# A change to a kernel

A Trainium2 kernel in raw Bass. Each change is traced through the code before it is run; then its result is given, and at the end why.

## The inputs

From the reference program:

~~~python
D_MODEL = 1024
BATCH = 1
SEQ = 1024
DEPTH = 2
DEC_BATCH = 8
DEC_SEQ = 4
PAST_LEN = 2048
PAGE_SIZE = 128
N_A_LAYERS = DEPTH // 2
N_B_LAYERS = DEPTH - N_A_LAYERS
SSM_GROUP = 16
SSM_GROUPS = D_MODEL // SSM_GROUP
SSM_STATE = 64
DT_MIN = 1e-3
DT_MAX = 1e-1
HEAD_DIM = 64
HEADS_PER_BRANCH = D_MODEL // HEAD_DIM
KV_HEADS_PER_BRANCH = 4
Q_PER_KV = HEADS_PER_BRANCH // KV_HEADS_PER_BRANCH
BRANCHES = ((128, 1), (512, 4), (2048, 16))
N_BRANCH = len(BRANCHES)
Q_WIDTH = N_BRANCH * HEADS_PER_BRANCH * HEAD_DIM
KV_WIDTH = N_BRANCH * 2 * KV_HEADS_PER_BRANCH * HEAD_DIM
ATTN_OUT = HEADS_PER_BRANCH * HEAD_DIM
D_FF = 4 * D_MODEL
ROPE_THETA = 10000.0
NORM_EPS = 1e-6
MAX_Q_BLOCK = 128
kernel_name = "yoco_s5_dilated_swa_decode_step"
~~~

The reference program's inputs, by name, type and shape:

~~~text
x_prompt: float32 [1, 1024, 1024]
x_sample: float32 [8, 4, 1024]
cache_kv_w128: float32 [8, 128, 2, 4, 64]
cache_kv_w512: float32 [8, 512, 2, 4, 64]
cache_kv_w2048: float32 [8, 2048, 2, 4, 64]
state_ssm_re: float32 [1, 8, 64, 64]
state_ssm_im: float32 [1, 8, 64, 64]
norm_mix: float32 [2, 1024]
norm_ffn: float32 [2, 1024]
ssm_a_re: float32 [1, 64, 64]
ssm_a_im: float32 [1, 64, 64]
ssm_log_dt: float32 [1, 64]
ssm_b_re: float32 [1, 64, 64, 16]
ssm_b_im: float32 [1, 64, 64, 16]
ssm_c_re: float32 [1, 64, 16, 64]
ssm_c_im: float32 [1, 64, 16, 64]
ssm_d: float32 [1, 1024]
w_glu: float32 [1, 1024, 2048]
kv_norm: float32 [1024]
w_kv: float32 [1024, 1536]
w_q: float32 [1, 1024, 3072]
w_o: float32 [1, 1024, 1024]
w_up: float32 [2, 1024, 4096]
w_down: float32 [2, 4096, 1024]
final_norm: float32 [1024]
~~~

## The kernel

This version passes the check below. Parts that the changes do not touch are left out, as marked.

~~~python
import concourse.bass as bass
from concourse import mybir
from contextlib import ExitStack
F32 = mybir.dt.float32
F32R = mybir.dt.float32r
ACT = mybir.ActivationFunctionType
ALU = mybir.AluOpType
AX = mybir.AxisListType
D = 1024
SEQ = 1024
NS, TS = 8, 4
NSMP = NS * TS
NT = SEQ + NSMP
KT = D // 128
TG, TW = 3, NT // 3
G, PST, GC = 64, 64, 16
NQ = G // 2
L = 8
NCH = SEQ // L
UC = NCH + NS
# ... lines 21 to 28 left out
RS_AT = H_AT + KT * NT * 4
TMP_AT = RS_AT + NT * 4
SMALL_AT = TMP_AT + 2 * NT * 4
XH_AT = SMALL_AT + 4096
XL_AT = XH_AT + KT * NT * 4
HIDH_AT = XL_AT + KT * NT * 4
# ... lines 35 to 44 left out
class Chain:
    def __init__(self, eng, sem, n=0):
        self.eng, self.sem, self.n = eng, sem, n
    def __call__(self, ins):
        self.n += 1
        ins.then_inc(self.sem, 1)
        self.eng.wait_ge(self.sem, self.n)
# ... lines 52 to 56 left out
class Mem:
# ... lines 58 to 61 left out
        self.ps = ctx.enter_context(nc.psum_tensor("PS", [128, 8, 512], F32))
        self.h = self.at("H", [128, KT, NT], F32, H_AT)
        self.rs = self.at("RS", [128, NT], F32, RS_AT)
        self.tmp = self.at("TMP", [128, 2, NT], F32, TMP_AT)
# ... lines 66 to 69 left out
        self.xh = self.at("XH", [128, KT, NT], F32R, XH_AT)
        self.xl = self.at("XL", [128, KT, NT], F32R, XL_AT)
# ... lines 72 to 76 left out
    def at(self, name, shape, dt, offset):
        return self.nc.alloc_sbuf_tensor_at(name, shape, dt, offset=self.base + offset)
    def dram(self, name, shape):
        return self.nc.dram_tensor(name, shape, F32).ap()
class Ahead:
    def __init__(self, nc, m, sig, loads, gain=None):
# ... lines 83 to 86 left out
        for slot, dst, src in self.loads:
            sp.dma_start(dst, src).then_inc(self.w_in[slot], 16)
    def hi(self, act):
        for s in range(2):
            act.wait_ge(self.w_in[s], self.per_slot)
            raw, wh = self.m.raw[:, s, :], self.m.wh[:, s, :]
            if self.gain is None:
                self.nc.scalar.activation(wh, raw, ACT.Copy).then_inc(self.w_hi, 1)
                continue
            for k in range(KT):
                c = slice(256 * k, 256 * k + 256)
                ins = self.nc.scalar.activation(wh[:, c], raw[:, c], ACT.Copy, scale=self.m.gain[:, self.gain, k:k + 1])
            ins.then_inc(self.w_hi, 1)
    def lo(self, dve):
        for s in range(2):
            dve.wait_ge(self.w_hi, s + 1)
            raw, wh, wl = self.m.raw[:, s, :], self.m.wh[:, s, :], self.m.wl[:, s, :]
            if self.gain is None:
                self.nc.vector.tensor_tensor(wl, raw, f32(wh), ALU.subtract).then_inc(self.w_lo, 1)
                continue
            for k in range(KT):
                c = slice(256 * k, 256 * k + 256)
                ins = self.nc.vector.scalar_tensor_tensor(out=wl[:, c], in0=raw[:, c], scalar=self.m.gain[:, self.gain, k:k + 1],
                                                          in1=f32(wh[:, c]), op0=ALU.mult, op1=ALU.subtract)
            ins.then_inc(self.w_lo, 1)
G_MIX0, G_MIX1, G_FFN0, G_FFN1, G_KV, G_FIN, G_SKIP = range(7)
def f32(ap):
    return ap.bitcast(F32)
def load_phase(nc, m, a):
    with ExitStack() as ctx:
        sig = Signals(m, "load")
# ... lines 118 to 121 left out
        block = ctx.enter_context(nc.Block())
# ... lines 123 to 125 left out
        def _(sp):
            xp = a["x_prompt"][0].rearrange("(t p) d -> p t d", p=128)
            sp.dma_start(m.ident[:], a["c_ident"]).then_inc(c_in, 16)
            for i in range(2):
                sp.dma_start(xt[:, 4 * i:4 * i + 4, :], xp[:, 4 * i:4 * i + 4, :]).then_inc(x_in[i], 16)
            sp.dma_start(xt[0:NSMP, 8, :], a["x_sample"].rearrange("n t d -> (n t) d")).then_inc(x_in[2], 16)
# ... lines 132 to 146 left out
        def _(dve):
            nc.vector.memset(m.eps[:], EPS)
            nc.vector.memset(m.tmp[:, 0, 0:128], 1.0).then_inc(ones_set, 1)
            dve.wait_ge(ones_set, 1)
            nc.vector.tensor_copy(m.ones[:], m.tmp[:, 0, 0:128])
            for u in range(0, 18, 2):
                t, half = u // 2, u % 2
                dve.wait_ge(turned, u + 1)
                n = nrow(t)
                nc.vector.tensor_copy(m.h[:, 4 * half:4 * half + 4, 128 * t:128 * t + n],
                                      m.ps[:, u % 8, :].rearrange("p (k c) -> p k c", k=4)[:, :, 0:n]).then_inc(kept, 1)
            dve.wait_ge(turned, 19)
            nc.vector.tensor_copy(m.gain[:].rearrange("p a k -> p (a k)"), m.ps[:, 2, 0:56])
# ... lines 160 to 176 left out
def norm_steps(nc, m, ahead=None):
    if m.norm_signals is None:
        sig = Signals(m, "norm")
        m.norm_signals = [sig(n) for n in ("squared", "sq_hi", "sq_lo", "summed", "mean", "root", "rs_step")]
    squared, sq_hi, sq_lo, summed, mean, root, rs_step = m.norm_signals
    now = m.norms
    at = KT * now
# ... lines 184 to 220 left out
        step = Chain(dve, rs_step, 4 * now)
# ... lines 222 to 228 left out
        sig = Signals(m, "split")
        m.split_signals = [sig(n) for n in ("scaled", "x_hi", "x_lo")]
    scaled, x_hi, x_lo = m.split_signals
    at = KT * m.splits
# ... lines 233 to 262 left out
def product(nc, m, bank, wh, wl, xh, xl, kn, sem, ready=None):
# ... lines 264 to 279 left out
def mlp_phase(nc, m, phase, gain, w_up, w_down):
# ... lines 281 to 283 left out
    with ExitStack() as ctx:
        sig = Signals(m, phase)
        ahead = Ahead(nc, m, sig, [(j, m.raw[:, j, :].rearrange("p (k n) -> p k n", k=KT),
# ... lines 287 to 290 left out
        block = ctx.enter_context(nc.Block())
        USED = (2, 4, 8, 12)
        def load(sp, c, j):
            raw = m.raw[:, j % 2, :]
            if j < 2:
                src = up_v[:, :, bass.ds(c * 512 + 256 * j, 256)]
                dst = raw.rearrange("p (k n) -> p k n", k=KT)
            else:
                src = down_v[:, bass.ds(c * 4, 4), 512 * (j - 2):512 * (j - 1)]
# ... lines 300 to 302 left out
        def _(sp):
            ahead.load(sp)
            def body(c):
                for j in range(4):
                    if isinstance(c, int) and c == NC_ - 1 and j >= 2:
                        continue
                    sp.wait_ge(w_lo, 4 * c + j + 1)
                    load(sp, c + (j + 2) // 4, (j + 2) % 4)
            peeled(sp, NC_, body)
# ... lines 312 to 405 left out
def mix_blocks(w, b, gated):
    wv = w.rearrange("(k p) n -> p k n", p=128)
# ... lines 408 to 411 left out
    sig = Signals(m, phase)
# ... lines 413 to 415 left out
def mix_product_phase(nc, m, phase, w, gated, ahead):
    NB = KT if gated else KT // 2
    with ExitStack() as ctx:
        sig = Signals(m, phase)
# ... lines 420 to 424 left out
        block = ctx.enter_context(nc.Block())
# ... lines 426 to 429 left out
        def last(c):
# ... lines 431 to 438 left out
        def _(sp):
            def body(c):
                for s in range(2):
                    if not last(c):
                        sp.wait_ge(w_lo, 2 * c + s + 1)
                        load(sp, 2 * c + s + 2, s)
            loop(sp, body)
        @block.scalar
        def _(act):
            def split_hi(b2, s):
                act.wait_ge(w_in[s], per_load * b2 + per_load)
                nc.scalar.activation(m.wh[:, s, :], m.raw[:, s, :], ACT.Copy).then_inc(w_hi, 1)
            def body(c):
                for s in range(2):
                    if gated:
# ... lines 454 to 456 left out
                        nc.scalar.activation(cols3(m.tmp[:, 0, :]), banks(m, 0), ACT.Sigmoid).then_inc(gate, 1)
# ... lines 458 to 462 left out
        def _(dve):
            def split_lo(n, s):
                dve.wait_ge(w_hi, n + 1)
                nc.vector.tensor_tensor(m.wl[:, s, :], m.raw[:, s, :], f32(m.wh[:, s, :]),
                                        ALU.subtract).then_inc(w_lo, 1)
            def body(c):
                for s in range(2):
                    if gated:
# ... lines 471 to 478 left out
                        nc.vector.tensor_tensor(hv, hv, m.tmp[:, 1, :], ALU.add).then_inc(added, 1)
                    else:
                        for i in range(2):
                            dve.wait_ge(done, 4 * c + 2 * s + i + 1)
                            hv = m.h[:, bass.ds(4 * c + 2 * s + i, 1), :].rearrange("p a (t n) -> p (a t) n", t=TG)
                            nc.vector.tensor_tensor(hv, banks(m, i), hv, ALU.add).then_inc(added, 1)
# ... lines 485 to 488 left out
        def _(pe):
            def body(c):
                first = isinstance(c, int) and c == 0
                for s in range(2):
                    pe.wait_ge(w_lo, 2 * c + s + 1)
                    wh, wl = m.wh[:, s, :], m.wl[:, s, :]
                    for i in range(2):
# ... lines 496 to 501 left out
                                pe.wait_ge(gated_out, 2 * c + s)
                        o = 128 * i
                        product(nc, m, 3 * i, lambda k: wh[:, 256 * k + o:256 * k + o + 128],
                                lambda k: wl[:, 256 * k + o:256 * k + o + 128], m.xh, m.xl, KT, done)
# ... lines 506 to 519 stand in the diff
PI_MAX = 3.1415925
class S5Mem:
# ... lines 522 to 528 stand in the diff
        self.ups = at("UPS", [128, 2, L, UC], F32, STG_AT)
        self.et = at("ET", [128, 4, 2, L, GC], F32, STG_AT)
        self.ksb = at("KSB", [32, 2, 8, 128], F32, STG_AT)
# ... lines 532 to 541 stand in the diff
        self.ldt = at("LDT", [NQ, 2], F32, XS_AT + 13824)
        self.h0r = at("H0R", [128, 2, 2, 128], F32, XS_AT + 13888)
        self.scr = at("SCR", [128, 32, NQ], F32, XS_AT + 15936)
        self.bblk = at("BBLK", [128, NQ, 2, 32], F32, TMP_AT)
        self.ud = m.dram("U_SCRATCH", (D, L, UC))
        self.yd = m.dram("Y_SCRATCH", (D, L, UC))
# ... lines 548 to 550 left out
def by_step(ap):
    return ap.rearrange("p (n t) -> p t n", t=TS)
def s5_norm_phase(nc, m, s, a):
# ... lines 554 to 560 stand in the diff
            pe_part(pe)
        @block.scalar
        def _(act):
            act_part(act)
        @block.vector
        def _(dve):
            nc.vector.memset(s.ups[:, :, 0:TS, NCH:UC], 0.0)
# ... lines 568 to 574 stand in the diff
                nc.vector.scalar_tensor_tensor(out=s.ups[:, k % 2, TS:L, NCH:UC], in0=by_step(m.h[:, k, SEQ:NT]),
                                               scalar=g, in1=by_step(m.rs[:, SEQ:NT]), op0=ALU.mult,
                                               op1=ALU.mult).then_inc(u_made, 1)
        @block.sync
# ... lines 579 to 592 stand in the diff
                pool.dma_start(s.braw[:, i], a["ssm_b_" + n][0].rearrange("(q r) p c -> (r p) q c", r=2)).then_inc(p_in, 16)
                cv = a["ssm_c_" + n][0].rearrange("(b g) c p -> (g c) b p", g=8)
                for r in range(2):
                    pool.dma_start(s.cst[:, i, :, r, :], cv).then_inc(p_in, 16)
                pool.dma_start(s.arow[:, i, :], a["ssm_a_" + n][0].rearrange("(q r) p -> q (r p)", r=2)).then_inc(p_in, 16)
                hv = a["state_ssm_" + n][0].rearrange("n (q r) p -> (n q) (r p)", r=2)
                for j in range(2):
# ... lines 600 to 619 stand in the diff
            shape = list(v.shape)
            shape[axis] = n
            return v.to_broadcast(shape)
        @block.tensor
        def _(pe):
# ... lines 625 to 630 left out
            mm.then_inc(par_t, 1)
            for i in range(2):
                for b in range(8):
# ... lines 634 to 639 stand in the diff
                    pe.wait_ge(e_kept, ch)
                for q in range(4):
                    for i in range(2):
# ... lines 643 to 657 stand in the diff
                    if b >= 2 and half == 0:
                        pe.wait_ge(k_kept, b - 1)
                    for j in range(4):
                        q = 8 * b + 4 * half + j
                        for i in range(2):
                            mm = nc.tensor.matmul(ps[0:32, 4 + 2 * (b % 2) + half, 128 * j:128 * j + 128], s.bblk[:, q, i, :],
# ... lines 664 to 669 stand in the diff
            for q in range(NQ):
                if q >= 4:
                    pe.wait_ge(y_kept0 if q % 2 == 0 else y_kept1, (q - 4) // 2 + 1)
                for r in range(2):
                    bank = 2 * (q % 4) + r
                    half = slice(64 * r, 64 * r + 64)
# ... lines 676 to 685 stand in the diff
            pe.wait_ge(y_kept1, 16)
            for i in range(2):
                nc.tensor.transpose(ps[0:NQ, 0, 128 * i:128 * i + 128], xfin[:, i, :], m.ident[:])
# ... lines 689 to 691 left out
            mm.then_inc(st_t, 1)
        @block.scalar
        def _(act):
            act.wait_ge(step_v, 1)
            nc.scalar.activation(S(3), S(2), ACT.Exp).then_inc(act_v, 1)
            act.wait_ge(step_v, 2)
            nc.scalar.activation(S(5), S(4), ACT.Exp).then_inc(act_v, 1)
# ... lines 699 to 714 stand in the diff
                    act.wait_ge(k_out, 16 * (b - 1))
                nc.scalar.activation(s.ksb[:, b % 2].rearrange("p q n -> p (q n)"),
                                     ps[0:32, 4 + 2 * (b % 2):6 + 2 * (b % 2), :].rearrange("p b n -> p (b n)"),
                                     ACT.Copy).then_inc(k_kept, 1)
            for q in range(1, NQ, 2):
                act.wait_ge(y_done, q + 1)
                nc.scalar.activation(s.u2[:, 2 * q:2 * q + 2, :], ps[:, 2 * (q % 4):2 * (q % 4) + 2, 0:UC],
                                     ACT.Copy).then_inc(y_kept1, 1)
        @block.vector
        def _(dve):
            nc.vector.tensor_copy(s.arow[:, 2, :].rearrange("q (r p) -> q r p", r=2), bc(s.ldt[:], 2, PST)).then_inc(dt_row, 1)
# ... lines 726 to 737 left out
            src = S(6)
            for part in PI_PARTS:
                step(nc.vector.scalar_tensor_tensor(out=S(7), in0=S(10), scalar=-part, in1=src, op0=ALU.mult, op1=ALU.add))
                src = S(7)
# ... lines 742 to 755 left out
            step(nc.vector.tensor_tensor(S(13), S(13), S(14), ALU.add))
            step(nc.vector.tensor_tensor(S(13), S(13), S(12), ALU.mult))
            step(nc.vector.tensor_tensor(S(14), li, ar, ALU.mult))
# ... lines 759 to 766 stand in the diff
            for i, (x, y, op) in enumerate(((0, 1, ALU.subtract), (1, 0, ALU.add))):
                nc.vector.tensor_tensor(qa, s.braw[:, x], zr, ALU.mult)
                step(nc.vector.tensor_tensor(qb, s.braw[:, y], zi, ALU.mult))
                step(nc.vector.tensor_tensor(s.bb[:, i], qa, qb, op))
            for r in range(2):
                half = slice(64 * r, 64 * r + 64)
                last = nc.vector.tensor_copy(s.bblk[half, :, :, 16 * r:16 * r + 16], s.bb[half].rearrange("p i q c -> p q i c"))
# ... lines 774 to 782 left out
            dve.wait_ge(par_t, 2)
            for i in range(2):
                for r in range(2):
# ... lines 786 to 792 stand in the diff
                    dve.wait_ge(et_turned, ch)
                pwr = [bc(s.pw[:, i, 7::-1, qs].rearrange("p t q -> p q t"), 3, GC) for i in range(2)]
                bv = [bc(s.bb[:, i, qs, :], 2, L) for i in range(2)]
                for i, (x, y, op) in enumerate(((0, 1, ALU.subtract), (1, 0, ALU.add))):
                    nc.vector.tensor_tensor(v3(pa, 4, L, GC), pwr[0], bv[x], ALU.mult)
                    step(nc.vector.tensor_tensor(v3(pb, 4, L, GC), pwr[1], bv[y], ALU.mult))
                    ins = nc.vector.tensor_tensor(s.et[:, :, i], v3(pa, 4, L, GC), v3(pb, 4, L, GC), op)
                    if i == 0:
# ... lines 801 to 836 stand in the diff
                last = nc.vector.tensor_tensor(sv[j], s.h0[:, x], lam4[y], ALU.mult)
            step(last)
            step(nc.vector.tensor_tensor(sv[0], sv[0], sv[1], ALU.subtract))
            step(nc.vector.tensor_tensor(sv[2], sv[2], sv[3], ALU.add))
            nc.vector.tensor_tensor(s.sx[:, 0], s.sx[:, 0], sv[0], ALU.add)
            nc.vector.tensor_tensor(s.sx[:, 1], s.sx[:, 1], sv[2], ALU.add).then_inc(scanned, 1)
            for q in range(0, NQ, 2):
                dve.wait_ge(y_done, q + 1)
                nc.vector.tensor_copy(s.u2[:, 2 * q:2 * q + 2, :], ps[:, 2 * (q % 4):2 * (q % 4) + 2, 0:UC]).then_inc(y_kept0, 1)
# ... lines 846 to 853 stand in the diff
                    sp.wait_ge(k_out, 16 * b)
                sp.dma_start(s.kd[:, 8 * b:8 * b + 8, :], s.ksb[:, b % 2]).then_inc(k_out, 16)
            sp.wait_ge(k_out, 64)
            sp.wait_ge(t_zero, 1)
            tv = s.t[:].rearrange("p (q r) n -> p q r n", r=2)
            for t in range(L):
                for r in range(2):
# ... lines 861 to 898 stand in the diff
                                               in1=s.yp[:, k].rearrange("p t j -> p j t"),
                                               op0=ALU.mult, op1=ALU.add)
                nc.vector.scalar_tensor_tensor(out=t[:, SEQ:NT].rearrange("p (n t) -> p n t", t=TS),
                                               in0=t[:, SEQ:NT].rearrange("p (n t) -> p n t", t=TS), scalar=d,
# ... lines 903 to 927 stand in the diff
        at = m.at
        self.ssb = at("SSB", [128, 3, 4, 256], F32, H_AT)
        self.raw2 = at("RAW2", [128, 2048], F32, H_AT)
# ... lines 931 to 943 left out
        self.qs = at("QS", [128, 3, 8, NSMP], F32, TOP_AT + 3840)
# ... lines 945 to 976 left out
    act_part, pe_part, dve_part, _ = norm_split(nc, m, None, ahead)
    with ExitStack() as ctx:
        spilled = Signals(m, "at")("spilled")
        block = ctx.enter_context(nc.Block())
        @block.sync
        def _(sp):
            ahead.load(sp)
            sp.dma_start(s.hd, m.h[:]).then_inc(spilled, 16)
            sp.wait_ge(spilled, 16)
        @block.tensor
        def _(pe):
            pe_part(pe)
        @block.scalar
        def _(act):
            act_part(act)
        @block.vector
        def _(dve):
            dve_part(dve)
def attention_phase(nc, m, s, a, outs, ahead):
    ps = m.ps
# ... lines 997 to 1008 left out
    with ExitStack() as ctx:
        sig = Signals(m, "at")
# ... lines 1011 to 1013 left out
        scores, maxed, ttr, expd, p_turned, p_kept0, p_kept1, pv, o_kept = (sig(n) for n in (
            "scores", "maxed", "ttr", "expd", "p_turned", "p_kept0", "p_kept1", "pv", "o_kept"))
        k_st, o_st, v_st, vs_st = [sig("k_st0"), sig("k_st1")], [sig(f"o_st{i}") for i in range(RO)], sig("v_st"), sig("vs_st")
        block = ctx.enter_context(nc.Block())
# ... lines 1018 to 1023 left out
        def _(pool):
            pool.dma_start(s.mask[:], a["c_mask"]).then_inc(mask_in, 16)
            for w in range(18):
# ... lines 1027 to 1038 left out
                src = wkv[:, :, 512 * b + 256 * h:512 * b + 256 * h + 256] if st == 0 else \
# ... lines 1040 to 1074 left out
        def _(act):
            def split_hi(w):
# ... lines 1077 to 1081 left out
                for k in range(KT):
                    ins = nc.scalar.activation(wh[:, k, :], raw_view(w)[:, k, :], ACT.Copy, scale=m.gain[:, g, k:k + 1])
                ins.then_inc(w_hi, 1)
            def keep_turned(b, st, t):
                p = PJ * b + 9 * st + t
                act.wait_ge(turn, p + 1)
                src = ps[:, 4 + p % 2, :]
# ... lines 1089 to 1097 left out
            def exps(u, b, t, gl):
# ... lines 1099 to 1102 left out
                for r in range(4):
                    c = 4 * gl + r
                    ins = nc.scalar.activation(s.p[:, u % 2, r, 0:w], s.ssb[:, u % 3, r, 0:w], ACT.Exp, scale=0.125,
# ... lines 1106 to 1139 left out
        def _(dve):
            count = [0]
            def split_lo(w):
# ... lines 1143 to 1145 left out
                for k in range(KT):
                    ins = nc.vector.scalar_tensor_tensor(out=wl[:, k, :], in0=raw_view(w)[:, k, :], scalar=m.gain[:, g, k:k + 1],
# ... lines 1148 to 1307 left out
def sample_phase(nc, m, s, a):
    ps = m.ps
    with ExitStack() as ctx:
        sig = Signals(m, "sm")
# ... lines 1312 to 1314 left out
        p_turned, kept_p, pv, out_kept = (sig(n) for n in ("p_turned", "kept_p", "pv", "out_kept"))
# ... lines 1316 to 1323 left out
        block = ctx.enter_context(nc.Block())
# ... lines 1325 to 1371 left out
        def _(dve):
            nc.vector.memset(qb[:], 0.0).then_inc(qb_zero, 1)
            dve.wait_ge(qb_zero, 1)
            for pair in range(2):
                for kl in range(2):
                    for r in range(2):
                        h0 = 8 * pair + 4 * kl + r
                        q0 = 4 * pair + 2 * kl
                        for b in range(3):
                            ins = nc.vector.tensor_copy(qb[64 * kl:64 * kl + 64, b, pair, :, h0:h0 + 3:2],
# ... lines 1382 to 1398 left out
            for pair in range(2):
                for kl in range(2):
                    for r in range(2):
                        h0 = 4 * pair + 2 * kl
                        src = pv_v[64 * kl:64 * kl + 64, pair, :, 4 * kl + r:4 * kl + r + 3:2]
# ... lines 1404 to 1467 left out
def combine_phase(nc, m, s, ahead):
    ps = m.ps
    with ExitStack() as ctx:
        sig = Signals(m, "co")
        o_in, h_in, step_s, ex, exd, summed, turned, x_hi, x_lo = (sig(n) for n in (
# ... lines 1473 to 1477 left out
        block = ctx.enter_context(nc.Block())
# ... lines 1479 to 1493 left out
        def _(act):
            for t in range(NTT):
                act.wait_ge(ex, t + 1)
                nc.scalar.activation(cc[:, t % 2, 5:8, :], cc[:, t % 2, 2:5, :], ACT.Exp).then_inc(exd, 1)
                act.wait_ge(turned, t + 1)
                b = 2 * (t % 2)
                nc.scalar.activation(m.xh[:, :, 128 * t:128 * t + 128], ps[:, b:b + 2, :].rearrange("p b (k n) -> p (b k) n", k=4),
                                     ACT.Copy).then_inc(x_hi, 1)
                if t == NTT - 2:
                    ahead.hi(act)
            nc.scalar.activation(m.xh[:, :, SEQ:NT], s.at_s[:], ACT.Copy).then_inc(x_hi, 1)
# ... lines 1505 to 1536 left out
        def _(pe):
            for t in range(NTT):
                pe.wait_ge(summed, t + 1)
                if t >= 2:
                    pe.wait_ge(x_lo, t - 1)
                for k in range(KT):
                    mm = nc.tensor.transpose(ps[:, 2 * (t % 2) + k // 4, 128 * (k % 4):128 * (k % 4) + 128],
                                             o3[:, t % 2, 0, 128 * k:128 * k + 128], m.ident[:])
                mm.then_inc(turned, 1)
def final_phase(nc, m, outs):
    ps = m.ps
    with ExitStack() as ctx:
        sig = Signals(m, "fin")
        act_part, pe_part, dve_part, _ = norm_steps(nc, m)
        scaled, turned, kept0, kept1 = (sig(n) for n in ("scaled", "turned", "kept0", "kept1"))
        y_out = [sig("y_out0"), sig("y_out1")]
        yf = m.at("YF", [128, KT, NT], F32, XH_AT)
        yr = m.at("YR", [128, 2, D], F32, XL_AT)
        block = ctx.enter_context(nc.Block())
# ... lines 1556 to 1558 left out
        def _(pe):
            pe_part(pe)
            pe.wait_ge(scaled, KT)
            for t in range(9):
                n = rows(t)
                if t >= 2:
                    pe.wait_ge(kept0, t - 1)
                    pe.wait_ge(kept1, t - 1)
                for k in range(KT):
                    mm = nc.tensor.transpose(ps[0:n, 4 + 2 * (t % 2) + k // 4, 128 * (k % 4):128 * (k % 4) + 128],
                                             yf[:, k, 128 * t:128 * t + n], m.ident[:])
                mm.then_inc(turned, 1)
        @block.scalar
        def _(act):
            act_part(act)
            for t in range(9):
                n = rows(t)
                act.wait_ge(turned, t + 1)
                if t >= 2:
                    act.wait_ge(y_out[t % 2], 16 * (t // 2))
                nc.scalar.activation(yr[0:n, t % 2, 0:512], ps[0:n, 4 + 2 * (t % 2), :], ACT.Copy).then_inc(kept0, 1)
        @block.vector
        def _(dve):
            dve_part(dve)
            for k in range(KT):
                nc.vector.scalar_tensor_tensor(out=yf[:, k, :], in0=m.h[:, k, :], scalar=m.gain[:, G_FIN, k:k + 1],
                                               in1=m.rs[:], op0=ALU.mult, op1=ALU.mult).then_inc(scaled, 1)
            for t in range(9):
                n = rows(t)
                dve.wait_ge(turned, t + 1)
                if t >= 2:
                    dve.wait_ge(y_out[t % 2], 16 * (t // 2))
                nc.vector.tensor_copy(yr[0:n, t % 2, 512:1024], ps[0:n, 5 + 2 * (t % 2), :]).then_inc(kept1, 1)
        @block.sync
        def _(sp):
            for t in range(9):
                n = rows(t)
                sp.wait_ge(kept0, t + 1)
                sp.wait_ge(kept1, t + 1)
                dst = outs[0][0, 128 * t:128 * t + 128, :] if t < NTT else outs[1].rearrange("n t d -> (n t) d")
                sp.dma_start(dst, yr[0:n, t % 2, :]).then_inc(y_out[t % 2], 16)
            sp.wait_ge(y_out[0], 16 * 5)
            sp.wait_ge(y_out[1], 16 * 4)
def program(nc, a, outs):
    with ExitStack() as ctx:
# ... lines 1604 to 1611 stand in the diff
        mlp_phase(nc, m, "mlp0", G_FFN0, a["w_up"][0], a["w_down"][0])
        kv = attention_ahead(nc, m, a)
        attention_norm_phase(nc, m, at, kv)
# ... lines 1615 to 1621 left out
_SHAPES = [(1, SEQ, D), (NS, TS, D)] + [(1, min(w, SEQ), 2, NKV, HD) for w, _ in BR] + [(NS, TS, 2, NKV, HD)] * 3 \
    + [(1, 1, G, PST)] * 2 + [(1, NS, G, PST)] * 2
def _constants(np):
# ... lines 1625 to 1628 left out
    for b, (_, dil) in enumerate(BR):
# ... lines 1630 to 1647 left out
    nn, tt = np.arange(32) // TS, np.arange(32) % TS
# ... lines 1649 to 1657 left out
def kernel(**inputs):
# ... lines 1659 to 1665 left out
    outs = [nc.dram_tensor(f"out_{i}", s, F32, kind="ExternalOutput").ap() for i, s in enumerate(_SHAPES)]
# ... lines 1667 to 1669 left out
~~~

## The check

Each version is built for the chip and then run in the instruction-level simulator with its race detector on. The run must end, and the outputs must be finite and agree with the reference within bounds. A version can fail by a data race, a semaphore race, a deadlock, NaN or inf, wrong values, a read of memory that it has not written, or a refusal by the build. The simulator fills memory that was never written with NaN and refuses most reads of bytes that still belong to an earlier tile.

## Change 1, to the kernel above

~~~diff
--- before.py
+++ after.py
@@ -506,14 +506,15 @@
             loop(pe, body)
 U2_AT = XH_AT
 XS_AT = U2_AT + G * UC * 4
-T_AT = XS_AT + (NCH + 1) * 2 * NQ * 4
+T_AT = XS_AT + UC * 2 * NQ * 4
 W_AT = T_AT + G * 128 * 4
 STG_AT = W_AT + NQ * 2 * 144 * 4
 PW_AT = STG_AT + 2 * L * UC * 4
 CRI_AT = PW_AT + 2 * 9 * NQ * 4
 BB_AT = CRI_AT + 2 * NQ * GC * 4
-H0_AT = BB_AT + 2 * NQ * GC * 4
-SX_AT = H0_AT + 2 * NS * NQ * 4
+LAM_AT = BB_AT + 2 * NQ * GC * 4
+SX_AT = LAM_AT + 4 * NQ * 4
+YPS_AT = SX_AT + 2 * NS * NQ * 4
 TWO_PI_INV = 0.15915494309189535
 MAGIC = 12582912.0
 PI_PARTS = (6.28125, 0.0019340515136718750, 1.2556659146e-06)
@@ -522,7 +523,7 @@
     def __init__(self, m):
         at = m.at
         self.u2 = at("U2", [128, G, UC], F32, U2_AT)
-        self.xs = at("XS", [128, NCH + 1, 2, NQ], F32, XS_AT)
+        self.xs = at("XS", [128, UC, 2, NQ], F32, XS_AT)
         self.e = at("E", [128, NQ, 2, 128], F32, T_AT)
         self.t = at("T", [128, G, 128], F32, T_AT)
         self.w = at("W", [128, NQ, 2, 9, GC], F32, W_AT)
@@ -532,10 +533,13 @@
         self.pw = at("PW", [128, 2, 9, NQ], F32, PW_AT)
         self.cri = at("CRI", [128, 2, NQ, GC], F32, CRI_AT)
         self.bb = at("BB", [128, 2, NQ, GC], F32, BB_AT)
-        self.h0 = at("H0", [128, 2, NS, NQ], F32, H0_AT)
+        self.h0 = at("H0", [128, 2, NS, NQ], F32, SMALL_AT + 1808)
+        self.lam = at("LAM", [128, 2, 2, NQ], F32, LAM_AT)
+        self.wt = at("WT", [128, 4, 9, GC], F32, STG_AT + 4096)
+        self.ncr = at("NCR", [128, NQ, GC], F32, STG_AT + 4096 + 2304)
         self.sx = at("SX", [128, 2, NS, NQ], F32, SX_AT)
-        self.yp = at("YP", [128, KT, L, NCH], F32, HIDH_AT)
-        self.yps = at("YPS", [128, KT, TS, NS], F32, HIDH_AT + KT * SEQ * 4)
+        self.yp = at("YP", [128, KT, L, NCH], F32, T_AT)
+        self.yps = at("YPS", [128, KT, TS, NS], F32, YPS_AT)
         self.braw = at("BRAW", [128, 2, NQ, GC], F32, XS_AT)
         self.cst = at("CST", [128, 2, 8, 2, PST], F32, XS_AT + 4096)
         self.arow = at("AROW", [NQ, 3, 128], F32, XS_AT + 12288)
@@ -554,7 +558,8 @@
     with ExitStack() as ctx:
         sig = Signals(m, "u")
         act_part, pe_part, dve_part, _ = norm_steps(nc, m)
-        zeroed, u_made, u_out, u_in, p_in = sig("zeroed"), sig("u_made"), sig("u_out"), sig("u_in"), sig("p_in")
+        u_made, p_in = sig("u_made"), sig("p_in")
+        u_out = [sig("u_out0"), sig("u_out1")]
         block = ctx.enter_context(nc.Block())
         @block.tensor
         def _(pe):
@@ -568,7 +573,7 @@
             dve_part(dve)
             for k in range(KT):
                 if k >= 2:
-                    dve.wait_ge(u_out, 16 * (k - 1))
+                    dve.wait_ge(u_out[k % 2], 16 * (k // 2))
                 g = m.gain[:, G_MIX0, k:k + 1]
                 nc.vector.scalar_tensor_tensor(out=s.ups[:, k % 2, :, 0:NCH], in0=by_chunk(m.h[:, k, 0:SEQ]), scalar=g,
                                                in1=by_chunk(m.rs[:, 0:SEQ]), op0=ALU.mult, op1=ALU.mult).then_inc(u_made, 1)
@@ -579,14 +584,9 @@
         def _(sp):
             for k in range(KT):
                 sp.wait_ge(u_made, 2 * k + 2)
-                if k:
-                    sp.wait_ge(u_out, 16 * k)
-                sp.dma_start(s.ud[128 * k:128 * k + 128], s.ups[:, k % 2]).then_inc(u_out, 16)
-            sp.wait_ge(u_out, 16 * KT)
-            src = s.ud.rearrange("(g c) t n -> c t g n", c=GC)
-            for t in range(L):
-                sp.dma_start(s.u2[GC * t:GC * t + GC, :, :], src[:, t]).then_inc(u_in, 16)
-            sp.wait_ge(u_in, 16 * L)
+                if k >= 2:
+                    sp.wait_ge(u_out[k % 2], 16 * (k // 2))
+                sp.dma_start(s.ud[128 * k:128 * k + 128], s.ups[:, k % 2]).then_inc(u_out[k % 2], 16)
         @block.gpsimd
         def _(pool):
             for i, n in enumerate(("re", "im")):
@@ -600,20 +600,23 @@
                     pool.dma_start(s.h0r[:, i, j, :], hv[128 * j:128 * j + 128, :]).then_inc(p_in, 16)
             pool.dma_start(s.ldt[:], a["ssm_log_dt"][0].rearrange("(q r) -> q r", r=2)).then_inc(p_in, 16)
             pool.wait_ge(p_in, 16 * 13)
-def s5_phase(nc, m, s, outs):
+    return u_out
+def s5_phase(nc, m, s, outs, u_out):
     ps = m.ps
     with ExitStack() as ctx:
         sig = Signals(m, "s5")
         dt_row, par_t, par_v, act_v, step_v = sig("dt_row"), sig("par_t"), sig("par_v"), sig("act_v"), sig("step_v")
         bb_ready, w_ready, et_ready, et_turned, e_kept = (sig(n) for n in ("bb_ready", "w_ready", "et_ready", "et_turned", "e_kept"))
         inc_done, inc_kept, k_done, k_kept, k_out, t_zero, t_in = (sig(n) for n in ("inc_done", "inc_kept", "k_done", "k_kept", "k_out", "t_zero", "t_in"))
-        scanned, y_done, y_kept0, y_kept1, y_out, y_in, st_t, st_kept, st_out = (sig(n) for n in (
-            "scanned", "y_done", "y_kept0", "y_kept1", "y_out", "y_in", "st_t", "st_kept", "st_out"))
+        u_in, us_in, c_ready, w_step = sig("u_in"), sig("us_in"), sig("c_ready"), sig("w_step")
+        scanned, y_done, y_kept0, y_kept1, y_out0, y_out1, y_in, st_t, st_kept, st_out = (sig(n) for n in (
+            "scanned", "y_done", "y_kept0", "y_kept1", "y_out0", "y_out1", "y_in", "st_t", "st_kept", "st_out"))
         block = ctx.enter_context(nc.Block())
+        y_out = [y_out0, y_out1]
         S = lambda i: s.scr[:, i, :]
         strow = m.at("STROW", [128, 6, 128], F32, BB_AT)
-        xfin = m.at("XFIN", [128, 2, NQ], F32, SMALL_AT + 1856)
-        xtmp = m.at("XTMP", [128, 2, 2, NQ], F32, SMALL_AT + 1344)
+        xfin = m.at("XFIN", [128, 2, NQ], F32, TMP_AT + 8192)
+        xtmp = m.at("XTMP", [128, 2, 2, NQ], F32, SMALL_AT + 1296)
         stmp = m.at("STMP", [128, 4, NS, NQ], F32, CRI_AT)
         def bc(ap, axis, n):
             v = ap.unsqueeze(axis)
@@ -634,6 +637,18 @@
                     mm = nc.tensor.transpose(ps[:, 2 + 2 * i + b // 4, 128 * (b % 4):128 * (b % 4) + 128],
                                              s.cst[:, i, b].rearrange("p r c -> p (r c)"), m.ident[:])
             mm.then_inc(par_t, 1)
+            def increments(ch):
+                pe.wait_ge(e_kept, ch + 1)
+                if ch == 0:
+                    pe.wait_ge(u_in, 16 * L)
+                for q in range(4 * ch, 4 * ch + 4):
+                    if q >= 4:
+                        pe.wait_ge(inc_kept, q - 3)
+                    for i in range(2):
+                        for r in range(2):
+                            mm = nc.tensor.matmul(ps[64 * r:64 * r + 64, q % 4, UC * i:UC * i + UC],
+                                                  s.e[:, q, i, 64 * r:64 * r + 64], s.u2[:, 2 * q + r, :], start=True, stop=True)
+                    mm.then_inc(inc_done, 1)
             for ch in range(8):
                 pe.wait_ge(et_ready, ch + 1)
                 if ch:
@@ -643,15 +658,9 @@
                         mm = nc.tensor.transpose(ps[:, 6 + q // 2, 256 * (q % 2) + 128 * i:256 * (q % 2) + 128 * i + 128],
                                                  s.et[:, q, i].rearrange("p t c -> p (t c)"), m.ident[:])
                 mm.then_inc(et_turned, 1)
-            for q in range(NQ):
-                pe.wait_ge(e_kept, q // 4 + 1)
-                if q >= 4:
-                    pe.wait_ge(inc_kept, q - 3)
-                for i in range(2):
-                    for r in range(2):
-                        mm = nc.tensor.matmul(ps[64 * r:64 * r + 64, q % 4, UC * i:UC * i + UC],
-                                              s.e[:, q, i, 64 * r:64 * r + 64], s.u2[:, 2 * q + r, :], start=True, stop=True)
-                mm.then_inc(inc_done, 1)
+                if ch:
+                    increments(ch - 1)
+            increments(7)
             for b in range(4):
                 pe.wait_ge(w_ready, 1)
                 for half in range(2):
@@ -664,6 +673,7 @@
                                                   s.w[:, q, i, 0:L, :].rearrange("p t c -> p (t c)"), start=(i == 0), stop=(i == 1))
                 mm.then_inc(k_done, 1)
             pe.wait_ge(t_in, 16 * 16)
+            pe.wait_ge(us_in, 16 * TS)
             pe.wait_ge(scanned, 1)
             pe.wait_ge(inc_kept, NQ)
             pe.wait_ge(k_kept, 4)
@@ -676,10 +686,8 @@
                     nc.tensor.matmul(ps[:, bank, 0:UC], s.t[:, 2 * q + r, :], s.u2[:, 2 * q + r, :], start=True, stop=True)
                     for i in range(2):
                         wv = s.w[half, q, i, 1:9, :].rearrange("p t c -> p (t c)")
-                        nc.tensor.matmul(ps[:, bank, 0:NCH], wv, s.xs[half, 0:NCH, i, q], start=False, stop=False,
-                                         skip_group_check=True)
-                        mm = nc.tensor.matmul(ps[64:128, bank, NCH:UC], wv[:, 0:64], s.h0[half, i, :, q],
-                                              start=False, stop=False, skip_group_check=True)
+                        mm = nc.tensor.matmul(ps[:, bank, 0:UC], wv, s.xs[half, 0:UC, i, q], start=False, stop=False,
+                                              skip_group_check=True)
                 mm.then_inc(y_done, 1)
             pe.wait_ge(scanned, 2)
             pe.wait_ge(y_kept0, 16)
@@ -699,16 +707,20 @@
             act.wait_ge(step_v, 9)
             nc.scalar.activation(S(8), S(7), ACT.Sin).then_inc(act_v, 1)
             nc.scalar.activation(S(9), S(7), ACT.Sin, scale=0.5).then_inc(act_v, 1)
+            def keep_increments(ch):
+                for q in range(4 * ch, 4 * ch + 4):
+                    act.wait_ge(inc_done, q + 1)
+                    v = ps[:, q % 4, 0:2 * UC].rearrange("p (i n) -> p n i", i=2)
+                    nc.scalar.activation(s.xs[:, 1:NCH + 1, :, q], v[:, 0:NCH, :], ACT.Copy)
+                    nc.scalar.activation(s.sx[:, :, :, q], ps[:, q % 4, 0:2 * UC].rearrange("p (i n) -> p i n", i=2)[:, :, NCH:UC],
+                                         ACT.Copy).then_inc(inc_kept, 1)
             for ch in range(8):
                 act.wait_ge(et_turned, ch + 1)
                 nc.scalar.activation(s.e[:, 4 * ch:4 * ch + 4].rearrange("p q i s -> p (q i s)"),
                                      ps[:, 6:8, :].rearrange("p b n -> p (b n)"), ACT.Copy).then_inc(e_kept, 1)
-            for q in range(NQ):
-                act.wait_ge(inc_done, q + 1)
-                v = ps[:, q % 4, 0:2 * UC].rearrange("p (i n) -> p n i", i=2)
-                nc.scalar.activation(s.xs[:, 1:NCH + 1, :, q], v[:, 0:NCH, :], ACT.Copy)
-                nc.scalar.activation(s.sx[:, :, :, q], ps[:, q % 4, 0:2 * UC].rearrange("p (i n) -> p i n", i=2)[:, :, NCH:UC],
-                                     ACT.Copy).then_inc(inc_kept, 1)
+                if ch:
+                    keep_increments(ch - 1)
+            keep_increments(7)
             for b in range(4):
                 act.wait_ge(k_done, b + 1)
                 if b >= 2:
@@ -759,8 +771,8 @@
             step(nc.vector.tensor_tensor(S(15), S(11), ai, ALU.mult))
             step(nc.vector.tensor_tensor(S(14), S(14), S(15), ALU.subtract))
             step(nc.vector.tensor_tensor(S(14), S(14), S(12), ALU.mult))
-            pa = s.w[:, 0:8].rearrange("p q i t c -> p (q i t c)")
-            pb = s.w[:, 8:16].rearrange("p q i t c -> p (q i t c)")
+            pa = s.w[:, 28:30].rearrange("p q i t c -> p (q i t c)")
+            pb = s.w[:, 30:32].rearrange("p q i t c -> p (q i t c)")
             v3 = lambda ap, n, x, y: ap[:, 0:n * x * y].rearrange("p (n x y) -> p n x y", n=n, x=x)
             zr, zi = bc(S(13), 2, GC), bc(S(14), 2, GC)
             qa, qb = pa[:, 0:NQ * GC].rearrange("p (q c) -> p q c", c=GC), pb[:, 0:NQ * GC].rearrange("p (q c) -> p q c", c=GC)
@@ -786,7 +798,13 @@
                     half = slice(64 * r, 64 * r + 64)
                     src = ps[half, 2 + 2 * i:4 + 2 * i, :].rearrange("p b (q r c) -> p (b q) r c", r=2, c=GC)[:, :, r, :]
                     last = nc.vector.tensor_copy(s.cri[half, i], src)
-            step(last)
+            last.then_inc(c_ready, 1)
+            for i in range(2):
+                nc.vector.tensor_copy(s.lam[:, 0, i], s.pw[:, 0, 8, :])
+            nc.vector.tensor_copy(s.lam[:, 1, 0], s.pw[:, 1, 8, :])
+            nc.vector.tensor_scalar(s.lam[:, 1, 1], s.pw[:, 1, 8, :], -1.0, None, ALU.mult)
+            for i in range(2):
+                dve.wait_ge(u_out[i], 16 * (KT // 2))
             for ch in range(8):
                 qs = slice(4 * ch, 4 * ch + 4)
                 if ch:
@@ -801,36 +819,15 @@
                         step(ins)
                 ins.then_inc(et_ready, 1)
                 dve.wait_ge(et_ready, ch + 1)
-            dve.wait_ge(inc_done, NQ)
-            wa, wb = [s.t[:, 18 * j:18 * j + 18, :].rearrange("p g n -> p (g n)")[:, 0:2304].rearrange(
-                "p (q t c) -> p q t c", t=9, c=GC) for j in range(2)]
-            for h in range(2):
-                qs = slice(16 * h, 16 * h + 16)
-                pv = [bc(s.pw[:, i, :, qs].rearrange("p t q -> p q t"), 3, GC) for i in range(2)]
-                cv = [bc(s.cri[:, i, qs, :], 2, 9) for i in range(2)]
-                nc.vector.tensor_tensor(wa, pv[0], cv[0], ALU.mult)
-                step(nc.vector.tensor_tensor(wb, pv[1], cv[1], ALU.mult))
-                step(nc.vector.tensor_tensor(s.w[:, qs, 0], wa, wb, ALU.subtract))
-                step(nc.vector.tensor_tensor(wa, pv[1], cv[0], ALU.mult))
-                nc.vector.tensor_tensor(wb, pv[0], cv[1], ALU.mult)
-                step(nc.vector.tensor_scalar(wa, wa, -1.0, None, ALU.mult))
-                ins = nc.vector.tensor_tensor(s.w[:, qs, 1], wa, wb, ALU.subtract)
-                if h == 0:
-                    step(ins)
-                else:
-                    ins.then_inc(w_ready, 1)
-            dve.wait_ge(w_ready, 1)
-            nc.vector.memset(s.t[:], 0.0).then_inc(t_zero, 1)
             dve.wait_ge(inc_kept, NQ)
             step(nc.vector.memset(s.xs[:, 0], 0.0))
             tt = xtmp[:]
-            lam8 = bc(s.pw[:, :, 8, :], 2, 2)
             for j in range(NCH):
-                step(nc.vector.tensor_tensor(tt, lam8, bc(s.xs[:, j], 1, 2), ALU.mult))
+                step(nc.vector.tensor_tensor(tt, s.lam[:], bc(s.xs[:, j], 1, 2), ALU.mult))
                 step(nc.vector.tensor_tensor(s.xs[:, j + 1], s.xs[:, j + 1], tt[:, 0], ALU.add))
-                nc.vector.tensor_tensor(s.xs[:, j + 1, 0], s.xs[:, j + 1, 0], tt[:, 1, 1], ALU.subtract)
-                step(nc.vector.tensor_tensor(s.xs[:, j + 1, 1], s.xs[:, j + 1, 1], tt[:, 1, 0], ALU.add))
-            nc.vector.tensor_copy(xfin[:], s.xs[:, NCH]).then_inc(scanned, 1)
+                step(nc.vector.tensor_tensor(s.xs[:, j + 1], s.xs[:, j + 1], tt[:, 1, ::-1], ALU.add))
+            step(nc.vector.tensor_copy(xfin[:], s.xs[:, NCH]))
+            nc.vector.tensor_copy(s.xs[:, NCH:UC].rearrange("p n i q -> p i n q"), s.h0[:]).then_inc(scanned, 1)
             lam4 = [bc(s.pw[:, i, 4, :], 1, NS) for i in range(2)]
             sv = [stmp[:, i] for i in range(4)]
             for j, (x, y) in enumerate(((0, 0), (1, 1), (0, 1), (1, 0))):
@@ -846,8 +843,43 @@
             dve.wait_ge(st_t, 1)
             nc.vector.tensor_copy(strow[0:NQ, 0:2, :].rearrange("p i n -> p (i n)"), ps[0:NQ, 0, 0:256])
             nc.vector.tensor_copy(strow[:, 2:6, :].rearrange("p i n -> p (i n)"), ps[:, 1, :]).then_inc(st_kept, 1)
+        @block.gpsimd
+        def _(pool):
+            pool.wait_ge(c_ready, 1)
+            for i in range(2):
+                pool.wait_ge(u_out[i], 16 * (KT // 2))
+            wstep = Chain(pool, w_step)
+            wstep(nc.gpsimd.tensor_scalar(s.ncr[:], s.cri[:, 0], -1.0, None, ALU.mult))
+            for ch in range(8):
+                qs = slice(4 * ch, 4 * ch + 4)
+                if ch == 7:
+                    pool.wait_ge(et_ready, 8)
+                pv = [bc(s.pw[:, i, :, qs].rearrange("p t q -> p q t"), 3, GC) for i in range(2)]
+                cr, ci, ncr = (bc(x, 2, 9) for x in (s.cri[:, 0, qs, :], s.cri[:, 1, qs, :], s.ncr[:, qs, :]))
+                for i, (x, y) in enumerate(((cr, 0), (ncr, 1))):
+                    nc.gpsimd.tensor_tensor(s.w[:, qs, i], pv[y], x, ALU.mult)
+                    wstep(nc.gpsimd.tensor_tensor(s.wt[:], pv[1 - y], ci, ALU.mult))
+                    wstep(nc.gpsimd.tensor_tensor(s.w[:, qs, i], s.w[:, qs, i], s.wt[:], ALU.subtract))
+            nc.gpsimd.nop().then_inc(w_ready, 1)
+            pool.wait_ge(inc_done, NQ)
+            nc.gpsimd.memset(s.t[:], 0.0).then_inc(t_zero, 1)
+            yk = s.yd.rearrange("(k p) t n -> k p t n", p=128)
+            for rg in range(4):
+                pool.wait_ge(y_out[rg % 2], 16 * L * (rg // 2 + 1))
+                for k in (2 * rg, 2 * rg + 1):
+                    pool.dma_start(s.yp[:, k], yk[k, :, :, 0:NCH]).then_inc(y_in, 16)
+                    pool.dma_start(s.yps[:, k], yk[k, :, 0:TS, NCH:UC]).then_inc(y_in, 16)
+            pool.wait_ge(y_in, 32 * KT)
         @block.sync
         def _(sp):
+            src = s.ud.rearrange("(g c) t n -> c t g n", c=GC)
+            for i in range(2):
+                sp.wait_ge(u_out[i], 16 * (KT // 2))
+            for t in range(L):
+                sp.dma_start(s.u2[GC * t:GC * t + GC, :, :], src[:, t]).then_inc(u_in, 16)
+            sp.wait_ge(inc_done, NQ)
+            for t in range(TS):
+                sp.dma_start(s.u2[GC * t:GC * t + GC, :, NCH:UC], src[:, TS + t, :, NCH:UC]).then_inc(us_in, 16)
             for b in range(4):
                 sp.wait_ge(k_kept, b + 1)
                 if b:
@@ -861,38 +893,38 @@
                     sp.dma_start(tv[GC * t:GC * t + GC, :, r, GC * t:128],
                                  s.kd[16 * r:16 * r + 16, :, 0:128 - GC * t]).then_inc(t_in, 16)
             yv = s.yd.rearrange("(g c) t n -> c t g n", c=GC)
-            sp.wait_ge(y_kept0, 16)
-            sp.wait_ge(y_kept1, 16)
-            for t in range(L):
-                sp.dma_start(yv[:, t], s.u2[GC * t:GC * t + GC, :, :]).then_inc(y_out, 16)
+            for rg in range(4):
+                sp.wait_ge(y_kept0, 4 * rg + 4)
+                sp.wait_ge(y_kept1, 4 * rg + 4)
+                if rg >= 2:
+                    sp.wait_ge(y_out[rg % 2], 16 * L * (rg // 2))
+                gs = slice(16 * rg, 16 * rg + 16)
+                for t in range(L):
+                    sp.dma_start(yv[:, t, gs], s.u2[GC * t:GC * t + GC, gs, :]).then_inc(y_out[rg % 2], 16)
             sp.wait_ge(st_kept, 1)
             for i in range(2):
                 sp.dma_start(outs[8 + i].rearrange("a b (q r) p -> (a b q) (r p)", r=2), strow[0:NQ, i, :]).then_inc(st_out, 16)
                 ov = outs[10 + i].rearrange("a n (q r) p -> (a n q) (r p)", r=2)
                 for j in range(2):
                     sp.dma_start(ov[128 * j:128 * j + 128, :], strow[:, 2 + 2 * i + j, :]).then_inc(st_out, 16)
-            sp.wait_ge(y_out, 16 * L)
-            yk = s.yd.rearrange("(k p) t n -> k p t n", p=128)
-            for k in range(KT):
-                sp.dma_start(s.yp[:, k], yk[k, :, :, 0:NCH]).then_inc(y_in, 16)
-                sp.dma_start(s.yps[:, k], yk[k, :, TS:L, NCH:UC]).then_inc(y_in, 16)
-            sp.wait_ge(y_in, 32 * KT)
             sp.wait_ge(st_out, 96)
 def s5_gelu_phase(nc, m, s, ahead):
     with ExitStack() as ctx:
         sig = Signals(m, "gelu")
         u_made, summed, gelu, x_hi, x_lo = sig("u_made"), sig("summed"), sig("gelu"), sig("x_hi"), sig("x_lo")
         ge = m.at("GELU", [128, 2, NT], F32, TOP_AT)
+        order = [KT - 1] + list(range(KT - 1))
         block = ctx.enter_context(nc.Block())
         @block.vector
         def _(dve):
-            def add(k):
-                t = m.tmp[:, k % 2, :]
-                if k >= 2:
-                    dve.wait_ge(gelu, k - 1)
+            def add(i):
+                k = order[i]
+                t = m.tmp[:, i % 2, :]
+                if i >= 2:
+                    dve.wait_ge(gelu, i - 1)
                 nc.vector.scalar_tensor_tensor(out=t, in0=m.h[:, k, :], scalar=m.gain[:, G_MIX0, k:k + 1], in1=m.rs[:],
                                                op0=ALU.mult, op1=ALU.mult).then_inc(u_made, 1)
-                dve.wait_ge(u_made, k + 1)
+                dve.wait_ge(u_made, i + 1)
                 d = m.gain[:, G_SKIP, k:k + 1]
                 nc.vector.scalar_tensor_tensor(out=t[:, 0:SEQ].rearrange("p (j t) -> p j t", t=L),
                                                in0=t[:, 0:SEQ].rearrange("p (j t) -> p j t", t=L), scalar=d,
@@ -903,25 +935,28 @@
                                                in1=s.yps[:, k].rearrange("p t n -> p n t"),
                                                op0=ALU.mult, op1=ALU.add).then_inc(summed, 1)
             add(0)
-            ahead.lo(dve)
-            for k in range(KT):
-                if k + 1 < KT:
-                    add(k + 1)
-                dve.wait_ge(x_hi, k + 1)
-                nc.vector.tensor_tensor(m.xl[:, k, :], ge[:, k % 2, :], f32(m.xh[:, k, :]), ALU.subtract).then_inc(x_lo, 1)
+            for i, k in enumerate(order):
+                if i + 1 < KT:
+                    add(i + 1)
+                if i == 4:
+                    ahead.lo(dve)
+                dve.wait_ge(x_hi, i + 1)
+                nc.vector.tensor_tensor(m.xl[:, k, :], ge[:, i % 2, :], f32(m.xh[:, k, :]), ALU.subtract).then_inc(x_lo, 1)
         @block.sync
         def _(sp):
+            sp.wait_ge(summed, 1)
             ahead.load(sp)
         @block.scalar
         def _(act):
-            ahead.hi(act)
-            for k in range(KT):
-                act.wait_ge(summed, k + 1)
-                if k >= 2:
-                    act.wait_ge(x_lo, k - 1)
-                nc.scalar.activation(ge[:, k % 2, :], m.tmp[:, k % 2, :], ACT.Gelu_apprx_tanh).then_inc(gelu, 1)
-                act.wait_ge(gelu, k + 1)
-                nc.scalar.activation(m.xh[:, k, :], ge[:, k % 2, :], ACT.Copy).then_inc(x_hi, 1)
+            for i, k in enumerate(order):
+                act.wait_ge(summed, i + 1)
+                if i >= 2:
+                    act.wait_ge(x_lo, i - 1)
+                nc.scalar.activation(ge[:, i % 2, :], m.tmp[:, i % 2, :], ACT.Gelu_apprx_tanh).then_inc(gelu, 1)
+                act.wait_ge(gelu, i + 1)
+                nc.scalar.activation(m.xh[:, k, :], ge[:, i % 2, :], ACT.Copy).then_inc(x_hi, 1)
+                if i == 3:
+                    ahead.hi(act)
 RO = 4
 class AttnMem:
     def __init__(self, m):
@@ -1604,8 +1639,8 @@
         m = Mem(nc, ctx)
         s5, at = S5Mem(m), AttnMem(m)
         load_phase(nc, m, a)
-        s5_norm_phase(nc, m, s5, a)
-        s5_phase(nc, m, s5, outs)
+        u_out = s5_norm_phase(nc, m, s5, a)
+        s5_phase(nc, m, s5, outs, u_out)
         glu = mix_ahead(nc, m, "glu", a["w_glu"][0], True)
         s5_gelu_phase(nc, m, s5, glu)
         mix_product_phase(nc, m, "glu", a["w_glu"][0], True, glu)
~~~

### Trace

1. Hunks in order.
- Layout: XS grows to UC rows. H0 moves to SMALL_AT + 1808. LAM, WT, NCR and YPS_AT are new. YP moves onto T_AT.
- Norm phase: `u_out` becomes two semaphores that are returned, and the U2 load leaves this phase.
- s5 signals: `u_in`, `us_in`, `c_ready`, `w_step` and `y_out0/1` are added; XFIN and XTMP move.
- PE and ACT: increments are interleaved with the `et` chunks, banks 0 to 3 against 6 and 7. One matmul over UC columns replaces the separate h0 matmul.
- DVE: `pa`/`pb` move to w[28:32]; the W build and its `w_ready` wait go; the scan uses `lam`.
- Pool: builds W, zeroes T, loads YP.
- SP: loads U2, later the sample columns, and writes y in four groups.
- Gelu: channel order starts at KT-1, and the weight loads wait.

2. Space. From XH_AT: U2 34816, XS 136*64*4 = 34816, T 32768, W 36864, STG 8704, PW 2304, CRI 4096, BB 4096, LAM 512, SX 2048, YPS 1024; sum 162048. H 33792, RS 4224, TMP 8448 and SMALL 4096 add 50560, giving 212608 if H_AT is 0. The Trainium skill, on the SBUF page, gives 224 KiB less 16 KiB, which is 212992. That leaves a few hundred bytes at most; the lines for H_AT and `base` are left out. XTMP is SMALL 1296..1808 and H0 1808..3856, inside 4096; what lies below 1296 is left out. XFIN at TMP 8192..8448 starts where BBLK (8192 bytes) ends.

3. `u_out`. k = 0 and 1 do not wait; k = 2 waits u_out[0] >= 16; k = 7 waits u_out[1] >= 48. Each semaphore has one DMA in flight and ends at 64. SP, DVE and Pool all wait `16 * (KT // 2)` = 64 on both before reading U_SCRATCH or reusing STG. This closes.

4. Can PE and ACT deadlock? PE at ch = 1 transposes, then runs increments(0), which needs e_kept 1 and u_in 128. ACT gives e_kept 2, then keeps q 0..3. At ch = 2, increments(1) waits inc_kept 1..4, which keep_increments(0) supplies. At the end increments(7) needs e_kept 8 and inc_kept up to 28, supplied by the keeps of chunks 0..6. No cycle appears.

5. Does ACT writing XS early hit the parameters lying there (BRAW, CST, SCR)? The first xs write follows inc_done 1, which follows e_kept 1 and so et_ready 1. By then the printed DVE work on scr and braw, and the cst transposes, are over. The H0R reading lines are partly left out, but lie before the chunk loop as far as printed.

6. Samples and values. UPS holds sample steps in 4..7 and zeros in 0..3, so increments need no h0. After inc_done 32, SP copies steps 4..7 into u2 rows of steps 0..3; the causal T makes outputs 0..3 right, and yps reads `0:TS`. The scan: tt[1,0] = pi*xr and tt[1,1] = -pi*xi, and `tt[:, 1, ::-1]` adds -pi*xi to the real part and pi*xr to the imaginary. xs[128:136] receives h0 after xfin is copied and stepped. The arithmetic holds.

7. YP over T. Group rg writes yp[2rg], yp[2rg+1], which is T bytes 8192*rg to 8192*(rg+1), 512 bytes a group, so groups 16rg..16rg+15, q = 8rg..8rg+7. y_kept0/1 >= 4rg+4 covers exactly those q, and y_out follows. At rg = 2 SP waits y_out[0] >= 128 before adding to it. Pool waits 128, 128, 256, 256. Closed by `pool.wait_ge(y_out[rg % 2], 16 * L * (rg // 2 + 1))`.

8. Pool and its W scratch. WT is STG 4096..6400 and NCR 6400..8448; ET uses 0..4096. KSB later covers 0..8192, but only after k_done, which follows w_ready. The `nop` carrying w_ready is a sequencer instruction, which the Trainium skill's PSUM page says is no completion signal; here the preceding `wstep` has already waited for the last tensor_tensor, so it is harmless. `pa`/`pb` in w[28:32] are last read before et_ready 8, and Pool waits that at ch = 7. Signs agree: w[1] = pi*(-cr) - pr*ci.

9. What else does Pool read that another engine writes later? It reads `s.cri[:, 0, qs, :]` and `s.cri[:, 1, qs, :]` in every chunk, the last at qs = 28..31. `stmp = m.at("STMP", [128, 4, NS, NQ], F32, CRI_AT)` is 4*8*32*4 = 4096 bytes, exactly the whole of CRI. DVE writes it: `tensor_tensor(sv[j], ..., lam4[y], ALU.mult)`, first at `sv[0]` right after the scan.

10. Which wait orders those writes after Pool's reads? Formerly DVE built W itself and then had `dve.wait_ge(w_ready, 1)`; both are removed. The DVE waits now printed are u_out, et_turned, et_ready, then `dve.wait_ge(inc_kept, NQ)`, its own steps, and only after the sv work `dve.wait_ge(y_done, q + 1)`. Is inc_kept 32 downstream of Pool indirectly? It comes from ACT after inc_done 32, from PE after e_kept 8 and u_in. PE's `pe.wait_ge(w_ready, 1)` stands after increments(7), and ACT's k work stands after keep_increments(7). SP's u_in needs only u_out. None passes through w_step or w_ready.

11. So the order is left to time. DVE runs 128 trips of three chained ops before sv[0], while Pool does 8*2*3 ops of 576 elements, starting earlier or, at ch 7, after et_ready 8. Pool would probably finish first, so values could well be right, but nothing makes it so. The Trainium skill's overview states that engines run in parallel and synchronise only through semaphores. The hunk from the scan to the sv loop is printed whole, so no hidden wait stands there.

12. Remaining places. LAM is written by DVE before its later steps and read only by DVE. T zeroing waits inc_done 32, after E's last read. Gelu: `sp.wait_ge(summed, 1)` lets loads follow the reading of yp[7], the slice at the high end; the addresses of raw, wh and wl are left out.

13. Weighing. The removed `w_ready` wait leaves Pool's reads of CRI and DVE's STMP writes to the same 4096 bytes unordered on every schedule. A detector that goes by semaphore order would report it; one that sees only overlap in time might not. The tight space total and hidden addresses are lesser doubts. The forecast is a data race on CRI/STMP.

Verdict before the run: it fails with a data race (chance of passing: 14 in 100).

### Result

The version was refused by the build.

~~~text
AssertionError: SBUF tensor H0_74 offset=64784 not aligned to 32
  line 1702, in kernel: program(nc, aps, outs)
  line 1640, in program: s5, at = S5Mem(m), AttnMem(m)
  line 536, in __init__: self.h0 = at("H0", [128, 2, NS, NQ], F32, SMALL_AT + 1808)
  line 78, in at: return self.nc.alloc_sbuf_tensor_at(name, shape, dt, offset=self.base + offset)
~~~

## Trying a fix

H0 starts at 64784, 16 past a multiple of 32, because the change wrote `SMALL_AT + 1808`; `base + SMALL_AT` is 62976, which is aligned. XTMP at 1296 has the same slip. XTMP 1312..1824 and H0 1824..3872 are aligned, disjoint and inside 4096 bytes; moving upward avoids the left-out tensors below. Behind this, the change adds a net four semaphores: one fewer in the norm phase, five more in s5. The Trainium skill's overview gives 256 on the core, of which some are reserved, and a build with the offsets mended empties the set in `final_phase`. Four are saved where ordering already exists: `us_in` continues `u_in`, `y_out` continues `u_out` from 64, and `et_ready` replaces `c_ready`. Steps 9 and 10 show the missing `w_ready` wait before STMP is written; it returns after the scan.

~~~diff
--- before.py
+++ after.py
@@ -534,5 +534,5 @@
         self.cri = at("CRI", [128, 2, NQ, GC], F32, CRI_AT)
         self.bb = at("BB", [128, 2, NQ, GC], F32, BB_AT)
-        self.h0 = at("H0", [128, 2, NS, NQ], F32, SMALL_AT + 1808)
+        self.h0 = at("H0", [128, 2, NS, NQ], F32, SMALL_AT + 1824)
         self.lam = at("LAM", [128, 2, 2, NQ], F32, LAM_AT)
         self.wt = at("WT", [128, 4, 9, GC], F32, STG_AT + 4096)
@@ -609,13 +609,13 @@
         bb_ready, w_ready, et_ready, et_turned, e_kept = (sig(n) for n in ("bb_ready", "w_ready", "et_ready", "et_turned", "e_kept"))
         inc_done, inc_kept, k_done, k_kept, k_out, t_zero, t_in = (sig(n) for n in ("inc_done", "inc_kept", "k_done", "k_kept", "k_out", "t_zero", "t_in"))
-        u_in, us_in, c_ready, w_step = sig("u_in"), sig("us_in"), sig("c_ready"), sig("w_step")
-        scanned, y_done, y_kept0, y_kept1, y_out0, y_out1, y_in, st_t, st_kept, st_out = (sig(n) for n in (
-            "scanned", "y_done", "y_kept0", "y_kept1", "y_out0", "y_out1", "y_in", "st_t", "st_kept", "st_out"))
+        u_in, w_step = sig("u_in"), sig("w_step")
+        scanned, y_done, y_kept0, y_kept1, y_in, st_t, st_kept, st_out = (sig(n) for n in (
+            "scanned", "y_done", "y_kept0", "y_kept1", "y_in", "st_t", "st_kept", "st_out"))
         block = ctx.enter_context(nc.Block())
-        y_out = [y_out0, y_out1]
+        y_out = u_out
         S = lambda i: s.scr[:, i, :]
         strow = m.at("STROW", [128, 6, 128], F32, BB_AT)
         xfin = m.at("XFIN", [128, 2, NQ], F32, TMP_AT + 8192)
-        xtmp = m.at("XTMP", [128, 2, 2, NQ], F32, SMALL_AT + 1296)
+        xtmp = m.at("XTMP", [128, 2, 2, NQ], F32, SMALL_AT + 1312)
         stmp = m.at("STMP", [128, 4, NS, NQ], F32, CRI_AT)
         def bc(ap, axis, n):
@@ -674,5 +674,5 @@
                 mm.then_inc(k_done, 1)
             pe.wait_ge(t_in, 16 * 16)
-            pe.wait_ge(us_in, 16 * TS)
+            pe.wait_ge(u_in, 16 * (L + TS))
             pe.wait_ge(scanned, 1)
             pe.wait_ge(inc_kept, NQ)
@@ -799,5 +799,5 @@
                     src = ps[half, 2 + 2 * i:4 + 2 * i, :].rearrange("p b (q r c) -> p (b q) r c", r=2, c=GC)[:, :, r, :]
                     last = nc.vector.tensor_copy(s.cri[half, i], src)
-            last.then_inc(c_ready, 1)
+            step(last)
             for i in range(2):
                 nc.vector.tensor_copy(s.lam[:, 0, i], s.pw[:, 0, 8, :])
@@ -829,4 +829,5 @@
             step(nc.vector.tensor_copy(xfin[:], s.xs[:, NCH]))
             nc.vector.tensor_copy(s.xs[:, NCH:UC].rearrange("p n i q -> p i n q"), s.h0[:]).then_inc(scanned, 1)
+            dve.wait_ge(w_ready, 1)
             lam4 = [bc(s.pw[:, i, 4, :], 1, NS) for i in range(2)]
             sv = [stmp[:, i] for i in range(4)]
@@ -846,5 +847,5 @@
         @block.gpsimd
         def _(pool):
-            pool.wait_ge(c_ready, 1)
+            pool.wait_ge(et_ready, 1)
             for i in range(2):
                 pool.wait_ge(u_out[i], 16 * (KT // 2))
@@ -866,5 +867,5 @@
             yk = s.yd.rearrange("(k p) t n -> k p t n", p=128)
             for rg in range(4):
-                pool.wait_ge(y_out[rg % 2], 16 * L * (rg // 2 + 1))
+                pool.wait_ge(y_out[rg % 2], 16 * (KT // 2) + 16 * L * (rg // 2 + 1))
                 for k in (2 * rg, 2 * rg + 1):
                     pool.dma_start(s.yp[:, k], yk[k, :, :, 0:NCH]).then_inc(y_in, 16)
@@ -880,5 +881,5 @@
             sp.wait_ge(inc_done, NQ)
             for t in range(TS):
-                sp.dma_start(s.u2[GC * t:GC * t + GC, :, NCH:UC], src[:, TS + t, :, NCH:UC]).then_inc(us_in, 16)
+                sp.dma_start(s.u2[GC * t:GC * t + GC, :, NCH:UC], src[:, TS + t, :, NCH:UC]).then_inc(u_in, 16)
             for b in range(4):
                 sp.wait_ge(k_kept, b + 1)
@@ -898,5 +899,5 @@
                 sp.wait_ge(y_kept1, 4 * rg + 4)
                 if rg >= 2:
-                    sp.wait_ge(y_out[rg % 2], 16 * L * (rg // 2))
+                    sp.wait_ge(y_out[rg % 2], 16 * (KT // 2) + 16 * L * (rg // 2))
                 gs = slice(16 * rg, 16 * rg + 16)
                 for t in range(L):
~~~

Both addresses are aligned and the semaphore total returns to that of the passing kernel. Reused counts follow every earlier wait: sample loads follow PE's `u_in` 128, and output DMAs follow all waits for `u_out` 64, so thresholds become 192 and 320. `et_ready` 1 comes after the CRI copies, and `w_ready` adds no cycle. The left-out addresses of raw, wh and wl are the main remaining risk. Chance of passing: 80 in 100.

The patched version passed the check.

The patched version passed; it was not run on a chip. The patch cures the misplacement. No printed result shows that "a build with the offsets mended empties the set"; only the net four is recounted from the code. The pass also proves neither the semaphore savings nor the `w_ready` wait separately. With `et_ready` for `c_ready`, Pool gives up overlap with the first `et` chunk. DVE's scan may still overlap the W build.

## Why change 1 failed

As called here, the allocator takes only SBUF offsets that are multiples of 32 bytes. The rule comes from the message; the Trainium skill's SBUF page asks for a start at a multiple of the element size, which H0's offset meets for fp32. Before the change XTMP at 1344 = 42 * 32 and XFIN at 1856 = 58 * 32 kept it. `S5Mem(m)` is constructed before any phase is traced, so the build stops there.

On a chip. The build refuses this version, so no program exists and nothing reaches a chip.

The trace in hindsight. Step 2 went wrong. It wrote "XTMP is SMALL 1296..1808 and H0 1808..3856, inside 4096", checking bounds and overlap and taking any byte offset as acceptable. Dividing each new offset by 32 would have shown remainder 16 twice. The printed code hinted at the granularity: 1344, 1856, 13824, 13888, 15936 and 3840 are all multiples of 32.

The space doubt in step 2 can now be settled. The message's offset less 1808 gives base + SMALL_AT, which puts XH_AT at 67072; adding 162048 gives 229120, which is 256 bytes under 224 KiB (229376). The patched version keeps that end address and was built.

The second fault argued in steps 9 to 11 is supported by the printed code, but the build stopped earlier, so no run shows it. The patched version orders those accesses with `dve.wait_ge(w_ready, 1)` before the `sv` loop. Step 13's forecast, and with it the verdict, named the wrong failure: a build refusal is met before any run.

Step 1 listed the added semaphores without counting them against what a kernel can allocate; the kernel's total is not printed, so whether they would exceed it cannot be recounted here.

To carry over. When a change moves or adds tensors at hand-computed SBUF offsets, check each new offset against the allocator's 32-byte alignment, as well as for overlap and fit, before tracing any synchronisation.
